# A change to a kernel

A Trainium2 kernel in Tile. Each change is traced through the code before it is run; then its result is given, and at the end why.

## The inputs

From the reference program:

~~~python
D_MODEL = 2048
BATCH = 1
SEQ = 256
DEPTH = 2
MIX_WIDTH = 2048
CONV_WIDTH = 1024
CONV_KERNEL = 31
MOBA_HEADS = 8
MOBA_HEAD_DIM = 128
MOBA_WIDTH = MOBA_HEADS * MOBA_HEAD_DIM
MOBA_BLOCK = 256
MOBA_TOPK = 3
MOBA_QCHUNK = 32
EVEN_IN = 3 * CONV_WIDTH + 4 * MOBA_WIDTH
DSA_HEADS = 16
DSA_HEAD_DIM = 128
DSA_WIDTH = DSA_HEADS * DSA_HEAD_DIM
Q_LORA = 512
KV_LORA = 256
IDX_HEADS = 16
IDX_DIM = 64
DSA_TOPK_MAX = 256
DSA_QCHUNK = 128
ODD_IN = Q_LORA + KV_LORA + IDX_DIM + IDX_HEADS + DSA_WIDTH
N_EVEN = (DEPTH + 1) // 2
N_ODD = DEPTH // 2
EPS = 1e-6
DEPTH_2 = 1
N_DN_HEADS = 8
DN_HEAD_DIM = 128
DN_WIDTH = N_DN_HEADS * DN_HEAD_DIM
N_FOURIER_GROUPS = 8
FOURIER_GROUP_DIM = 128
FOURIER_WIDTH = N_FOURIER_GROUPS * FOURIER_GROUP_DIM
CONV_WIDTH_2 = 5
CHUNK = 64
D_FF = 4 * D_MODEL
N_BRANCHES = 2
SPLIT_SIZES = (DN_WIDTH, DN_WIDTH, DN_WIDTH, DN_WIDTH, FOURIER_WIDTH, 4 * N_DN_HEADS, N_BRANCHES * D_MODEL)
IN_WIDTH = int(sum(SPLIT_SIZES))
def setup_inputs(seed=0):
    out = dict(first_inputs(seed))
    for name, value in second_inputs(seed + 1).items():
        if name != "x":
            out[name + "_2"] = value
    return out
def setup_inputs(seed=0):
    import zlib
    import numpy as np
    out = dict(_drawn_inputs(seed))
    spreads = {}
    factors = {'even_norm': 7.755,
     'even_b_glu': 8.0,
     'even_b_dw': 6.25,
     'even_conv_ln_g': 8.0,
     'even_conv_ln_b': 8.0,
     'even_b_pw': 7.255,
     'odd_norm': 4.294,
     'odd_q_norm': 5.846,
     'odd_kv_norm': 8.0,
     'odd_ik_ln_g': 5.805,
     'odd_ik_ln_b': 6.809,
     'g_mix_2': 4.341,
     'g_dn_head_2': 22.498,
     'g_mlp_2': 12.021,
     'g_final_2': 8.425}
    for name, (base, spread) in spreads.items():
        noise = np.random.default_rng([zlib.crc32(name.encode()), seed]).standard_normal(out[name].shape)
        drawn = base * np.exp(spread * noise) if base else spread * noise
        out[name] = jnp.asarray(drawn.astype(out[name].dtype))
    for name, factor in factors.items():
        out[name] = (out[name] * factor).astype(out[name].dtype)
    return out
~~~

## The kernel

This version passes the check below. Parts that the changes do not touch are left out, as marked.

~~~python
import math
from functools import partial
from contextlib import ExitStack
import numpy as np
import concourse.bass as bass
import concourse.tile as tile
from concourse import mybir
from concourse._compat import with_exitstack
F32 = mybir.dt.float32
F32R = mybir.dt.float32r
BF16 = mybir.dt.bfloat16
AF = mybir.ActivationFunctionType
ALU = mybir.AluOpType
AX = mybir.AxisListType
PSUM = bass.MemoryType.PSUM
P = 128
T = 256
D = 2048
EPS = 1e-6
EPS2 = 128 * EPS * EPS
NEG = -1e30
GONE = -3e38
RK, RB = 2, 5
WK, WB = 2, 3
PACE = 1.4
DB = 7
PACE2 = 0.57
Y1, Y2 = 8, 8
ORD = ((0, 1, 2, 3), (4, 5, 6, 7, 8, 9))
COLS = [
    ("even_norm", 16), ("b_glu", 16), ("b_dw", 8), ("ln_g", 8), ("ln_b", 8), ("b_pw", 8),
    ("odd_norm", 16), ("q_norm", 4), ("kv_norm", 2), ("ik_g", 1), ("ik_b", 1),
    ("final_norm", 16), ("g_mix", 16), ("g_mlp", 16), ("g_head", 1), ("w_dw", 248), ("conv_w", 120),
]
COL_AT = {}
_n = 0
for _k, _w in COLS:
    COL_AT[_k] = (_n, _w)
    _n += _w
NCOLS = _n
@with_exitstack
def body(ctx: ExitStack, tc: tile.TileContext, I, out, stop=None, dbg=None):
    nc = tc.nc
    cst = ctx.enter_context(tc.tile_pool(name="cst", bufs=1))
    wp = ctx.enter_context(tc.tile_pool(name="wp", bufs=3))
    act = ctx.enter_context(tc.tile_pool(name="act", bufs=4))
    tmp = ctx.enter_context(tc.tile_pool(name="tmp", bufs=2))
    pan = ctx.enter_context(tc.tile_pool(name="pan", bufs=2, space=PSUM))
    pms = ctx.enter_context(tc.tile_pool(name="pms", bufs=4, space=PSUM))
    g0 = cst.tile([P, 16], F32, name="g0")
    with tc.high_priority():
        nc.sync.dma_start(g0, I["cols"][:, 0:16])
    cols = cst.tile([P, NCOLS], F32, name="cols")
    nc.gpsimd.dma_start(cols, I["cols"])
    kons = cst.tile([P, 128 + 384], F32, name="kons")
    nc.gpsimd.dma_start(kons, I["kons"])
    ident = kons[:, 0:128]
    cmask = kons[:, 128:512]
    ones = cst.tile([P, P], F32, name="ones")
    nc.vector.memset(ones, 1.0)
    eps = cst.tile([P, 1], F32, name="eps")
    nc.vector.memset(eps, EPS)
    eps2 = cst.tile([P, 1], F32, name="eps2")
    nc.vector.memset(eps2, EPS2)
    def col(name, j, n=1):
        o, _ = COL_AT[name]
        return cols[:, o + j : o + j + n]
    blk = ExitStack()
    b1 = blk.enter_context(tc.tile_pool(name="b1", bufs=1))
    xres = b1.tile([P, 2, D], F32, name="xres")
    def ms(name, tag="ms"):
        return pms.tile([P, 512], F32, name=name, tag=tag, bufs=2)
    def mb(name):
        return ms(name, "mb")
    def ps_panel(name):
        return pan.tile([P, 2, 512], F32, name=name, tag="pan")
    aside, due = [], [0.0]
    def split_w(raw, nk, ncol, name):
        with tc.high_priority():
            hi = wp.tile([P, WK, 512], F32R, name=f"wh_{name}", tag="wh", bufs=WB)
            lo = wp.tile([P, WK, 512], F32R, name=f"wl_{name}", tag="wl", bufs=WB)
            h, l = hi[:, :nk, :ncol], lo[:, :nk, :ncol]
            nc.scalar.copy(h, raw)
            sub = nc.vector.tensor_sub(l, raw, h.bitcast(F32))
        if aside:
            with tc.issue_after(sub.ins):
                due[0] += PACE * nk
                while aside and due[0] >= 1:
                    due[0] -= 1
                    aside.pop(0)()
        if behind:
            with tc.issue_after(sub.ins):
                run_behind(PACE2 * nk)
        return h, l
    behind, paid = [], [0.0]
    def run_behind(us=None):
        paid[0] += us or 0
        while behind and (us is None or paid[0] > 0):
            try:
                paid[0] -= next(behind[0])
            except StopIteration:
                behind.pop(0)
        if not behind:
            paid[0] = 0.0
    def finish_aside():
        while aside:
            aside.pop(0)()
    uid = [0]
    here = [b1]
    def gemm(W, c0, ncol, kts, xs, mode, ps, before=None):
        n = len(kts)
        at = 0
        rk = 2 if before else RK
        for s in range(0, n, rk):
            grp = kts[s : s + rk]
            uid[0] += 1
            if before and s % 4 == 0:
                before(s // 4)
            with tc.high_priority():
                raw = wp.tile([P, RK, 512], F32, name=f"wr_{uid[0]}", tag="wr", bufs=RB)
                nc.sync.dma_start(
                    raw[:, : len(grp), :ncol],
                    W[grp[0] * P : (grp[-1] + 1) * P, c0 : c0 + ncol].rearrange(
                        "(k p) c -> p k c", p=P
                    ),
                )
            for u in range(0, len(grp), WK):
                sub = grp[u : u + WK]
                wh, wl = split_w(raw[:, u : u + len(sub), :ncol], len(sub), ncol, f"{uid[0]}_{u}")
                for k, kt in enumerate(sub):
                    xh, xl = xs(kt)
                    first, last = at == 0, at == n - 1
                    at += 1
                    if mode == "A":
                        for tt in range(2):
                            o = ps[:, tt, :ncol]
                            t0, t1 = tt * P, (tt + 1) * P
                            nc.tensor.matmul(o, xh[:, t0:t1], wh[:, k, :], start=first, stop=False)
                            nc.tensor.matmul(o, xh[:, t0:t1], wl[:, k, :], start=False, stop=False)
                            nc.tensor.matmul(o, xl[:, t0:t1], wh[:, k, :], start=False, stop=last)
                    else:
                        for j in range((ncol + P - 1) // P):
                            m = min(P, ncol - j * P)
                            o = ps[:m, j // 2, (j % 2) * T : (j % 2 + 1) * T]
                            c = slice(j * P, j * P + m)
                            st = first and j % 2 == 0
                            nc.tensor.matmul(o, wh[:, k, c], xh, start=st, stop=False, skip_group_check=True)
                            nc.tensor.matmul(o, wh[:, k, c], xl, start=False, stop=False, skip_group_check=True)
                            nc.tensor.matmul(o, wl[:, k, c], xh, start=False, stop=last, skip_group_check=True)
    def panel_pair(name, dt=F32R, tag="x"):
        h = act.tile([P, 4, T], dt, name=f"{name}h", tag=f"{tag}h")
        l = act.tile([P, 4, T], dt, name=f"{name}l", tag=f"{tag}l")
        return h, l
    def lookup(pairs):
        return lambda kt: (pairs[kt // 4][0][:, kt % 4, :], pairs[kt // 4][1][:, kt % 4, :])
    def split(hi, lo, src):
        nc.scalar.copy(hi, src)
        nc.vector.tensor_sub(lo, src, hi.bitcast(F32))
    def rsqrt_of(o, ss, n, add=EPS):
        uid[0] += 1
        w = ss.shape[1]
        pool = here[0] if w > 2 else tmp
        a = pool.tile([P, w], F32, name=f"rs_{uid[0]}", tag=f"rs{w}", bufs=1 if w > 2 else 2)
        nc.scalar.activation(o, ss, AF.Abs_reciprocal_sqrt, scale=1.0 / n, bias=eps if add == EPS else eps2)
        nc.vector.scalar_tensor_tensor(a, ss, n * add, o, ALU.add, ALU.mult)
        nc.vector.scalar_tensor_tensor(a, a, -0.5 / n, o, ALU.mult, ALU.mult)
        nc.vector.scalar_tensor_tensor(o, a, 1.5, o, ALU.add, ALU.mult)
    def row_bcast(r, name):
        rb = cst.tile([P, 512], F32, name=name, tag="rbc", bufs=2)
        ps = ms(f"{name}_ps")
        for tt in range(2):
            dg = tmp.tile([P, P], F32, name=f"{name}_dg{tt}", tag="dg")
            nc.vector.tensor_scalar(dg, ident, r[:, tt : tt + 1], None, op0=ALU.mult)
            nc.tensor.matmul(ps[:, tt * P : (tt + 1) * P], ones, dg, start=True, stop=True)
        nc.scalar.copy(rb[:, 0:T], ps[:, 0:T])
        nc.scalar.copy(rb[:, T : 2 * T], ps[:, 0:T])
        return rb
    def mul_rows(o, ps, rb):
        with tc.high_priority():
            nc.vector.tensor_tensor(
                o.rearrange("p (a b) t -> p a (b t)", a=2), ps, rb[:, None, :].to_broadcast([P, 2, 512]), op=ALU.mult
            )
# ... lines 183 to 199 left out
    def attend(name, qT, kT, v0, v1, bias, scale):
# ... lines 201 to 203 left out
        S = b1.tile([P, 384], F32, name=f"{name}_S", tag="att_s", bufs=2)
        nc.vector.tensor_add(S, s[:, 0:384], bias)
        m = b1.tile([P, 8], F32, name=f"{name}_m", tag="att_m", bufs=2)
        cut = (slice(0, 128), slice(128, 384))
        for tt in range(2):
            nc.vector.tensor_reduce(m[:, tt : tt + 1], S[:, cut[tt]], AX.X, ALU.max)
# ... lines 210 to 221 left out
        PT = b1.tile([P, 384], F32, name=f"{name}_PT", tag="att_p", bufs=2)
# ... lines 223 to 227 left out
    def out_proj(W, kts, xs, name, gain, res, old=None):
        old = old or (lambda tt, p: res[:, tt, p * 512 : (p + 1) * 512])
        ss = cst.tile([P, 2, 4], F32, name=f"{name}_ss", tag="ss", bufs=2)
        pairs = []
        for p in range(4):
            ps = ps_panel(f"{name}_{p}")
            gemm(W, p * 512, 512, kts, xs, "A", ps)
            c = slice(p * 512, (p + 1) * 512)
            for tt in range(2):
                nc.vector.tensor_add(res[:, tt, c], ps[:, tt, :], old(tt, p))
                sq = tmp.tile([P, 512], BF16, name=f"{name}_sq{p}{tt}", tag="sq")
                nc.scalar.activation(sq, res[:, tt, c], AF.Square, accum_out=ss[:, tt, p : p + 1])
            pr = panel_pair(f"{name}_x{p}")
            transposed_pair(pr, [res[:, 0, c], res[:, 1, c]], gain, 4 * p, 4)
            pairs.append(pr)
        return pairs, ss
    def rstd_of(ss, name, n=D):
        t = cst.tile([P, 2], F32, name=f"{name}_sum", tag="rsum", bufs=2)
        r = cst.tile([P, 2], F32, name=f"{name}_r", tag=f"{name}_r")
        nc.vector.tensor_reduce(t, ss, AX.X, ALU.add)
        rsqrt_of(r, t, n)
        return r
    def done(name, srcs):
        if stop == name:
            for o, s in srcs:
                nc.sync.dma_start(o, s)
            return True
        return False
    start = ExitStack()
    e0 = start.enter_context(tc.tile_pool(name="ev0", bufs=1))
    xp = []
    acc = e0.tile([P, 4, T], F32, name="sumsq")
    def load_x(p):
        raw = e0.tile([P, 4, T], F32, name=f"xraw{p}", tag="xraw", bufs=4)
        pr = panel_pair(f"x0_{p}")
        with tc.high_priority():
            nc.sync.dma_start(raw, I["xT"][:, 4 * p : 4 * p + 4, :])
            for j in range(4):
                g = g0[:, 4 * p + j : 4 * p + j + 1]
                nc.scalar.activation(pr[0][:, j, :], raw[:, j, :], AF.Copy, scale=g)
                nc.vector.scalar_tensor_tensor(
                    pr[1][:, j, :], raw[:, j, :], g, pr[0][:, j, :].bitcast(F32), ALU.mult, ALU.subtract
                )
        xp.append(pr)
        if p == 0:
            nc.scalar.activation(acc, raw, AF.Square)
        else:
            sq = e0.tile([P, 4, T], F32, name=f"xsq{p}", tag="xsq", bufs=2)
            nc.scalar.activation(sq, raw, AF.Square)
            nc.gpsimd.tensor_add(acc, acc, sq)
    K16 = list(range(16))
    xs = lookup(xp)
# ... lines 280 to 284 left out
    rb = cst.tile([P, 512], F32, name="ev_rb", tag="rbc", bufs=2)
    rsqrt_of(rb[:, 0:T], ps[:, 0:T], D)
    nc.scalar.copy(rb[:, T : 2 * T], rb[:, 0:T])
    rt = cst.tile([P, 2], F32, name="ev_rt")
# ... lines 289 to 294 left out
    with tc.tile_pool(name="ev", bufs=2) as ev:
        W = I["even_w_in"]
        u, cacc = [], []
        def tap(o, i, w):
            nc.vector.scalar_tensor_tensor(o, i, col("w_dw", w), o, ALU.mult, ALU.add)
        for p in range(2):
            ps = ps_a0 if p == 0 else ps_panel(f"aval{p}")
            if p:
                gemm(W, p * 512, 512, K16, xs, "B", ps)
            uv = ev.tile([P, 4, T], F32, name=f"u{p}", tag="u")
# ... lines 305 to 307 left out
            sg = ev.tile([P, 4, T], F32, name=f"sg{p}", tag="sg", bufs=1)
# ... lines 309 to 311 left out
            for j in range(4):
                nc.vector.scalar_tensor_tensor(
                    uv[:, j, :], uv[:, j, :], col("b_glu", 4 * p + j), sg[:, j, :], ALU.add, ALU.mult
                )
            u.append(uv)
            ca = ev.tile([P, 4, T], F32, name=f"ca{p}", tag="ca")
            for j in range(4):
# ... lines 319 to 322 left out
            for s in range(1, 31):
                for j in range(4):
                    aside.append(partial(tap, ca[:, j, s:], uv[:, j, : T - s], (4 * p + j) * 31 + 30 - s))
            cacc.append(ca)
        q, k, v, ag = [], [], [], []
        for lst, c0, nm in ((q, 3072, "q"), (k, 4096, "k")):
            for p in range(2):
                ps = ps_panel(f"e{nm}{p}")
                gemm(W, c0 + p * 512, 512, K16, xs, "B", ps)
                t = ev.tile([P, 4, T], F32, name=f"e{nm}_{p}", tag=f"e{nm}")
                mul_rows(t, ps, rb)
                lst.append(t)
        for p in range(2):
            ps = ps_panel(f"ev{p}")
            gemm(W, 5120 + p * 512, 512, K16, xs, "A", ps)
            t = ev.tile([P, 2, 512], F32, name=f"ev_{p}", tag="evv")
            for tt in range(2):
                nc.scalar.activation(t[:, tt, :], ps[:, tt, :], AF.Copy, scale=rt[:, tt : tt + 1])
            v.append(t)
        for tt in range(2):
            tc.keep_in_program_order(nc.sync.dma_start(xres[:, tt, :], I["x"][tt * P : (tt + 1) * P, :]))
# ... lines 344 to 350 left out
        for p in range(2):
            ps = ps_panel(f"agate{p}")
            gemm(W, 2048 + p * 512, 512, K16, xs, "B", ps)
            t = ev.tile([P, 4, T], F32, name=f"ag_{p}", tag="ag")
            mul_rows(t, ps, rb)
            nc.scalar.activation(t, t, AF.Silu)
            ag.append(t)
        finish_aside()
        cps = ms("ln_mu")
        for c in range(8):
            nc.tensor.matmul(cps[:, 0:T], ones, cacc[c // 4][:, c % 4, :], start=c == 0, stop=c == 7)
        mu = ev.tile([P, T], F32, name="ln_mu_sb", tag="mu", bufs=1)
# ... lines 363 to 370 left out
        rl = ev.tile([P, T], F32, name="ln_r", tag="mu", bufs=1)
        rsqrt_of(rl, vps[:, 0:T], 1024)
        cp = []
        for p in range(2):
# ... lines 375 to 380 left out
            ch = ev.tile([P, 4, T], F32R, name=f"ch{p}", tag="ek")
            cl = ev.tile([P, 4, T], F32R, name=f"cl{p}", tag="u")
            split(ch, cl, ca)
            cp.append((ch, cl))
        yp = [None] * 4
        for p in range(2):
            ps = ps_panel(f"bgate{p}")
            gemm(W, 6144 + p * 512, 512, K16, xs, "B", ps)
            t = ev.tile([P, 4, T], F32, name=f"bg_{p}", tag="sg", bufs=1)
# ... lines 390 to 392 left out
            yp[2 + p] = panel_pair(f"y0_{2 + p}", tag="y")
            split(*yp[2 + p], q[p])
        cs = lookup(cp)
        for p in range(2):
# ... lines 397 to 403 left out
            yp[p] = panel_pair(f"y0_{p}", tag="y")
            split(*yp[p], ag[p])
    xp, ss = out_proj(I["even_w_out"], K16[8:] + K16[:8], lookup(yp), "eo", lambda kt: col("odd_norm", kt), xres)
    if done("x1", [(out[tt * P : (tt + 1) * P, :], xres[:, tt, :]) for tt in range(2)]):
# ... lines 408 to 412 left out
    with tc.tile_pool(name="od", bufs=2) as od:
        W = I["odd_w_in"]
        ps = ps_panel("cq")
        gemm(W, 0, 512, K16, xs, "A", ps)
        st = od.tile([P, 24], F32, name="od_st", tag="st", bufs=1)
        def rms_scale(ps, c0, n, at):
            for tt in range(2):
                sq = tmp.tile([P, 512], BF16, name=f"lsq{at}{tt}", tag="sq")
                nc.scalar.activation(
                    sq[:, :n], ps[:, tt, c0 : c0 + n], AF.Square, scale=rt[:, tt : tt + 1],
                    accum_out=st[:, at + tt : at + tt + 1],
                )
            rsqrt_of(st[:, at + 2 : at + 4], st[:, at : at + 2], n)
            nc.vector.tensor_mul(st[:, at + 2 : at + 4], st[:, at + 2 : at + 4], rt)
            return st[:, at + 2 : at + 4]
        r = rms_scale(ps, 0, 512, 0)
        lat = od.tile([P, 2, 512], F32, name="cqn", tag="ok")
        for tt in range(2):
            nc.vector.tensor_scalar(lat[:, tt, :], ps[:, tt, :], r[:, tt : tt + 1], None, op0=ALU.mult)
        cqp = (od.tile([P, 4, T], F32R, name="cqh", tag="cqh", bufs=1),
               od.tile([P, 4, T], F32R, name="cql", tag="cql", bufs=1))
# ... lines 434 to 437 left out
        lat2 = od.tile([P, 2, 384], F32, name="ckvn", tag="ov")
        for tt in range(2):
            nc.vector.tensor_scalar(lat2[:, tt, 0:256], ps[:, tt, 0:256], r[:, tt : tt + 1], None, op0=ALU.mult)
        kvp = (od.tile([P, 2, T], F32R, name="kvh", tag="kvh", bufs=1),
               od.tile([P, 2, T], F32R, name="kvl", tag="kvl", bufs=1))
        iw = od.tile([P, 2, 16], F32, name="iw", tag="iw", bufs=1)
# ... lines 444 to 465 left out
        ikT = od.tile([P, T], F32, name="ikT", tag="ikT", bufs=1)
# ... lines 467 to 470 left out
        for p in range(2):
            ps = ps_panel(f"iq{p}")
            gemm(I["odd_w_iq"], p * 512, 512, [0, 1, 2, 3], cqs, "B", ps)
            t = od.tile([P, 4, T], F32, name=f"iq_{p}", tag="oq")
            nc.scalar.copy(t.rearrange("p (a b) t -> p a (b t)", a=2), ps)
            iq.append(t)
        sc = od.tile([P, 384], F32, name="sc", tag="sc", bufs=1)
        for h in range(16):
            t = iq[h // 8][:, (h % 8) // 2, :]
            b = (h % 2) * 64
            ps = (ms if h % 2 else mb)(f"ix{h}")
            nc.tensor.matmul(ps[:, 0:128], t[b : b + 64, 0:128], ikT[b : b + 64, 0:128], start=True, stop=True)
            nc.tensor.matmul(ps[:, 128:384], t[b : b + 64, 128:256], ikT[b : b + 64, :], start=True, stop=True)
            rl = b1.tile([P, 384], F32, name=f"rl{h}", tag="att_s", bufs=2)
            nc.scalar.activation(rl, ps[:, 0:384], AF.Relu)
            prev = cmask if h == 0 else sc
            for tt, c in ((0, slice(0, 128)), (1, slice(128, 384))):
                nc.vector.scalar_tensor_tensor(
                    sc[:, c], rl[:, c], iw[:, tt, h : h + 1], prev[:, c], ALU.mult, ALU.add
                )
        m8 = od.tile([P, 2, 8], F32, name="m8", tag="m8", bufs=1)
        for _ in range(8):
            for tt, c in ((0, slice(0, 128)), (1, slice(128, 384))):
                nc.vector.max(out=m8[:, tt, :], in_=sc[:, c])
                nc.vector.match_replace(out=sc[:, c], in_to_replace=m8[:, tt, :], in_values=sc[:, c], imm_value=GONE)
# ... lines 496 to 498 left out
        for p in range(4):
            ps = ps_panel(f"og{p}")
            gemm(W, 848 + p * 512, 512, K16, xs, "B", ps)
            t = od.tile([P, 4, T], F32, name=f"og_{p}", tag="sg", bufs=4)
            mul_rows(t, ps, rb)
            nc.scalar.activation(t, t, AF.Silu)
            sg.append(t)
        yp = []
        for p in range(4):
            ps = ps_panel(f"oq{p}")
            gemm(I["odd_w_qb"], p * 512, 512, [0, 1, 2, 3], cqs, "B", ps)
            q = od.tile([P, 4, T], F32, name=f"oq_{p}", tag="oq")
# ... lines 511 to 513 left out
            k = od.tile([P, 4, T], F32, name=f"ok_{p}", tag="ok")
# ... lines 515 to 517 left out
            v = od.tile([P, 2, 512], F32, name=f"ov_{p}", tag="ov")
            nc.scalar.copy(v, ps)
            pr = panel_pair(f"y1_{p}", tag="y")
            for j in range(4):
                o = attend(
# ... lines 523 to 525 left out
                nc.vector.tensor_mul(sg[p][:, j, :], o, sg[p][:, j, :])
                split(pr[0][:, j, :], pr[1][:, j, :], sg[p][:, j, :])
            yp.append(pr)
    mid = blk.enter_context(tc.tile_pool(name="mid", bufs=1))
    fnb = mid.tile([P, D], F32, name="fnb")
    nc.gpsimd.dma_start(fnb, I["final_norm"].partition_broadcast(P))
    fgm = cst.tile([P, 16], F32, name="fgm")
    nc.vector.tensor_mul(fgm, col("final_norm", 0, 16), col("g_mix", 0, 16))
# ... lines 534 to 537 left out
    dr = ctx.enter_context(tc.tile_pool(name="dr", bufs=1, space=bass.MemoryType.DRAM))
    x2d = dr.tile([P, 2, D], F32, name="x2d")
    rf = rstd_of(ss, "fin1")
    ss = cst.tile([P, 2, 4], F32, name="x2_ss", tag="ss", bufs=2)
    for p in range(4):
        c = slice(p * 512, (p + 1) * 512)
        for tt in range(2):
            nc.vector.scalar_tensor_tensor(xres[:, tt, c], xres[:, tt, c], rf[:, tt : tt + 1], fnb[:, c], ALU.mult, ALU.mult)
            sq = tmp.tile([P, 512], BF16, name=f"x2_sq{p}{tt}", tag="sq")
            nc.scalar.activation(sq, xres[:, tt, c], AF.Square, accum_out=ss[:, tt, p : p + 1])
        nc.gpsimd.dma_start(x2d[:, :, c], xres[:, :, c])
    r2 = rstd_of(ss, "mix")
    rt = cst.tile([P, 2], F32, name="b2_rt")
# ... lines 551 to 554 left out
    gated = dr.tile([8, P, 4, T], F32, name="gated")
    zd = dr.tile([2, P, 4, T], F32, name="zd")
    with tc.tile_pool(name="b2", bufs=1) as b2:
        here[0] = b2
        W = I["w_in_2"]
        k2 = b2.tile([P, 896], F32, name="k2")
        nc.gpsimd.dma_start(k2, I["kons2"][:, 0:896])
        tri = [k2[:, 0:384], k2[:, 384:768]]
        lv = [k2[:, 768:832], k2[:, 832:896]]
        k2r = b2.tile([P, 6, P], F32R, name="k2r")
        stage = b2.tile([P, 512], F32, name="k2_in", tag="ef", bufs=2)
        nc.gpsimd.dma_start(stage, I["kons2"][:, 896:1408])
        nc.scalar.copy(k2r[:, 0:4, :].rearrange("p a c -> p (a c)"), stage)
        nc.scalar.copy(k2r[:, 4, :], ones)
        nc.scalar.copy(k2r[:, 5, :], ident)
        strict, after = [k2r[:, 0, :], k2r[:, 1, :]], [k2r[:, 2, :], k2r[:, 3, :]]
        ones_r, ident_r = k2r[:, 4, :], k2r[:, 5, :]
        B, GS = 32, P * P + P
        scr = [dr.tile([16 * GS], F32, name=f"scr{i}") for i in range(3)]
        as_mats = lambda t: t.rearrange("(g e) -> g e", e=GS)[:, 0 : P * P].rearrange("g (p c) -> p g c", c=P)
        as_blocks = lambda t: t.rearrange("(n e) -> n e", e=GS // 4)[:, 0 : B * P].rearrange("n (j c) -> n j c", c=P)[:, :, 0:B]
        zero = b2.tile([P, 4, T], F32, name="zero", tag="pre", bufs=2).rearrange("p a t -> p (a t)")
        nc.gpsimd.memset(zero, 0.0)
        for t in scr[1:]:
            for c0 in range(0, 16 * GS // P, 688):
                nc.gpsimd.dma_start(t.rearrange("(p c) -> p c", p=P)[:, c0 : c0 + 688], zero[:, 0:688])
        adt = b2.tile([P, 32], F32, name="adt")
        nc.gpsimd.dma_start(adt, I["adt"].partition_broadcast(P))
        lnb = b2.tile([P, 2, 16], F32, name="lnb")
        dech = b2.tile([P, 2, 16], F32R, name="dech")
        decl = b2.tile([P, 2, 16], F32, name="decl")
        def ef(name, shape=(P, 512), dt=F32):
            return b2.tile(list(shape), dt, name=name, tag="ef", bufs=2)
        def de(name, shape=(P, 512)):
            return b2.tile(list(shape), F32, name=name, tag="de", bufs=4)
        def dslot(name, dt=F32):
            return b2.tile([P, 4, T], dt, name=name, tag="d", bufs=DB)
        def projected(c0, name):
            ps = ps_panel(name)
            gemm(W, c0, 512, K16, xs, "B", ps)
            pre = b2.tile([P, 4, T], F32, name=f"{name}_pre", tag="pre", bufs=2)
            mul_rows(pre, ps, rb)
            return pre
        def convolved(c0, ft0, name):
            pre = projected(c0, name)
            cv = dslot(f"{name}_cv")
            for j in range(4):
                nc.scalar.activation(cv[:, j, :], pre[:, j, :], AF.Copy, scale=col("conv_w", (ft0 + j) * 5 + 2))
            for s in (0, 1, 3, 4):
                o = s - 2
                a, b = max(0, -o), T - max(0, o)
                for j in range(4):
                    nc.vector.scalar_tensor_tensor(
                        cv[:, j, a:b], pre[:, j, a + o : b + o], col("conv_w", (ft0 + j) * 5 + s), cv[:, j, a:b],
                        ALU.mult, ALU.add,
                    )
            nc.scalar.activation(cv, cv, AF.Silu)
            return cv
        def decays():
# ... lines 614 to 621 left out
            w = b2.tile([P, 6, 2, 32], F32, name="soft")
# ... lines 623 to 636 left out
            ea = b2.tile([P, 16], F32, name="ealog")
# ... lines 638 to 640 left out
            )
            split(dech, decl, c[:, :, 0:16])
        def delta(hf, q, k, v):
            n = f"d{hf}"
            yt = lambda name, tag: act.tile([P, 4, T], F32, name=name, tag=tag)
# ... lines 646 to 655 left out
            kn = b2.tile([P, 4, 8], F32, name=f"{n}_kn", tag="kn", bufs=2)
# ... lines 657 to 665 left out
            V = dslot(f"{n}_V").rearrange("p a (b c) -> p (a b c)", b=2).rearrange("p (t f) -> p t f", t=2)
            for tt in range(2):
# ... lines 668 to 670 left out
                for h in range(4):
                    c = slice(h * P, (h + 1) * P)
                    nc.scalar.activation(V[:, tt, c], ps[:, c], AF.Copy, scale=w[:, 4 * tt + h : 4 * tt + h + 1])
                yield 1.0
            Rd = [b2.tile([P, 4, 384], F32, name=f"{n}_R{d}", tag="R", bufs=2) for d in range(2)]
            Aw = [b2.tile([P, 4, 384], F32, name=f"{n}_A{d}", tag="A", bufs=2) for d in range(2)]
            diag = [Rd[0][:, :, 128:384], Rd[1][:, :, 0:256]]
            diag = [t.rearrange("p h (u c) -> p h u c", u=2) for t in diag]
            off = [Rd[0][:, :, 0:128], Rd[1][:, :, 256:384]]
            cuts = ((slice(0, 256), slice(256, 384)), (slice(0, 128), slice(128, 384)))
            for h in range(4):
                G = de(f"{n}_G{h}")
                H = de(f"{n}_H{h}")
                for t, o in ((k, G), (q, H)):
# ... lines 685 to 690 left out
                    for jt in range(2):
                        c = slice(jt * T, (jt + 1) * T)
                        nc.scalar.activation(o[:, c], ps[:, c], AF.Copy, scale=s_[:, 4 * jt + h : 4 * jt + h + 1])
                    yield 0.6
                for d in range(2):
                    hd = d * 8 + 4 * hf + h
                    cut = cuts[d]
                    gm = []
                    for w in (dech.bitcast(F32), decl):
                        g = b2.tile([P, 384], F32R, name=f"{n}_gm{h}{d}{len(gm)}", tag="gm", bufs=3)
                        for tt in range(2):
                            nc.scalar.activation(g[:, cut[tt]], tri[d][:, cut[tt]], AF.Copy, scale=w[:, tt, hd : hd + 1])
                        gm.append(g)
                        yield 0.5
                    ps = mb(f"{n}_D{h}{d}")
                    far, at, dg = (
                        (slice(256, 384), slice(0, 128), slice(128, 384)) if d == 0
                        else (slice(0, 128), slice(256, 384), slice(0, 256))
                    )
                    for g in gm:
                        nc.tensor.matmul(ps[:, 0:384], strict[d], g, start=g is gm[0], stop=False, skip_group_check=True)
                    for g in gm:
                        nc.tensor.matmul(ps[:, at], ones_r, g[:, far], start=False, stop=False, skip_group_check=True)
                    nc.tensor.matmul(
# ... lines 715 to 717 left out
                    F = de(f"{n}_F{h}{d}", (P, 384))
                    for tt in range(2):
                        nc.scalar.activation(F[:, cut[tt]], ps[:, cut[tt]], AF.Exp, bias=lnb[:, tt, hd : hd + 1])
                    c = slice(d * P, d * P + 384)
                    nc.vector.tensor_mul(Rd[d][:, h, :], F, G[:, c])
                    nc.vector.tensor_mul(Aw[d][:, h, :], F, H[:, c])
                    yield 0.7
            o = dslot(f"{n}_o")
            nc.scalar.activation(o, q, AF.Square, scale=(P * EPS) ** 0.5)
            yield 1.0
            mats = [as_mats(t) for t in scr]
            for d in range(2):
                for u in range(2):
                    nc.gpsimd.dma_start(mats[0][:, d * 8 + u : (d + 1) * 8 : 2, :], diag[d][:, :, u, :])
            flat = lambda t: t.rearrange("p a t -> p (a t)")
            N, S, U = flat(yt(f"{n}_N", "yh")), flat(yt(f"{n}_S", "yl")), flat(yt(f"{n}_U", "yh"))
            sq3 = lambda t, a=0, b=64: t[a:b, :].rearrange("p (j i) -> p j i", j=B)
            nc.gpsimd.dma_start(sq3(N, 0, 32), as_blocks(scr[0])[0:32])
            nc.gpsimd.dma_start(sq3(U, 32, 64), as_blocks(scr[0])[32:64])
            nc.vector.tensor_copy(sq3(N, 32, 64), sq3(U, 32, 64).rearrange("p j i -> p i j"))
            nc.gpsimd.memset(S[0:64, :], 0.0)
            nc.gpsimd.memset(S[0:64, 0 : B * B : B + 1], 1.0)
            yield Y1
            N3, S3, U3 = sq3(N), sq3(S), sq3(U)
# ... lines 742 to 749 left out
            for t, lo, hi in ((scr[1], S, U), (scr[2], U, S)):
                nc.gpsimd.dma_start(as_blocks(t)[0:32], sq3(lo, 0, 32))
                nc.gpsimd.dma_start(as_blocks(t)[32:64], sq3(hi, 32, 64))
            yield 1.1
            X, Tr = [], []
            for d in range(2):
                for lst, m, tag in ((X, mats[1], "yh"), (Tr, mats[2], "yl")):
                    t = flat(yt(f"{n}_{tag}{d}", tag)).rearrange("p (g c) -> p g c", c=P)
                    nc.gpsimd.dma_start(t, m[:, d * 8 : (d + 1) * 8, :])
                    lst.append(t)
            yield Y2
            four = lambda t: t.rearrange("p (g c) -> p g c", c=P)
            eight = lambda t: t.rearrange("p (g c) -> p g c", c=64)
            pairs_ = lambda t: t.rearrange("p g (w x c) -> p g w x c", w=2, x=2)
            for d in range(2):
# ... lines 765 to 771 left out
                Z = flat(yt(f"{n}_Z{d}", "yl")).rearrange("p (g c) -> p g c", c=P)
                nc.gpsimd.memset(pairs_(Z)[:, :, :, 1 - x, :], 0.0)
                nc.vector.tensor_tensor(
                    pairs_(Z)[:, :, :, x, :], eight(zp).rearrange("p g (w c) -> p g w c", w=2),
# ... lines 776 to 779 left out
                for g in range(8):
                    nc.tensor.matmul(
                        eight(xp_)[:, g, :], Z[:, g, :], pairs_(X[d])[:, g, :, 1 - x, :], start=True, stop=True
                    )
                s, a0 = slice(64 * d, 64 * d + 64), (0, 96)[d]
                tp_ = mb(f"{n}_tz{d}")
                t8 = tp_[:, 0:256].rearrange("p (g c) -> p g c", c=32)
# ... lines 787 to 791 left out
                v4 = pairs_(X[d])[:, :, :, 1 - x, :]
                nc.vector.tensor_tensor(v4, v4, eight(xp_).rearrange("p g (w c) -> p g w c", w=2), op=ALU.subtract)
                yield 1.0
                r = slice(64 * (1 - d), 64 * (1 - d) + 64)
                zp = mb(f"{n}_z2{d}")
                for g in range(8):
                    nc.tensor.matmul(
                        eight(zp)[r, g, :], R8(g)[s, r], Tr[d][s, g, s], start=True, stop=True
                    )
                Z2 = flat(yt(f"{n}_Y{d}", "yl")).rearrange("p (g c) -> p g c", c=P)
                nc.scalar.copy(Z2[r, :, 0:64], eight(zp)[r])
                yield 0.5
                xp_ = mb(f"{n}_x2{d}")
                for g in range(8):
                    nc.tensor.matmul(
                        eight(xp_)[s, g, :], Z2[r, g, 0:64], X[d][r, g, r], start=True, stop=True
                    )
                nc.vector.tensor_tensor(X[d][s, :, r], X[d][s, :, r], eight(xp_)[s], op=ALU.subtract)
                yield 0.6
            Ws = []
            for d in range(2):
                ws = [None, None]
                for step in range(2):
                    tt = step if d == 0 else 1 - step
                    src = V[:, tt, :]
                    if step:
                        yp_ = mb(f"{n}_y{d}")
                        for h in range(4):
                            nc.tensor.matmul(
                                four(yp_)[:, h, :], off[d][:, h, :], four(ws[1 - tt])[:, h, :], start=True, stop=True
                            )
                        src = ef(f"{n}_v{d}")
                        nc.vector.tensor_tensor(src, V[:, tt, :], yp_, op=ALU.subtract)
                        yield 0.6
                    wp_ = mb(f"{n}_w{d}{tt}")
                    for h in range(4):
                        nc.tensor.matmul(
                            four(wp_)[:, h, :], X[d][:, 2 * h + tt, :], src[:, h * P : (h + 1) * P], start=True, stop=True
                        )
                    ws[tt] = de(f"{n}_W{d}{tt}")
                    nc.scalar.copy(ws[tt], wp_)
                    yield 0.5
                Ws.append(ws)
            for a in range(2):
                ps = mb(f"{n}_O{a}")
                for e in range(2):
                    h = 2 * a + e
                    oc = ps[:, e * T : (e + 1) * T]
                    o0, o1 = oc[:, 0:128], oc[:, 128:256]
                    jobs = (
                        (0, 0, o1, Aw[0][:, h, 0:128]),
                        (0, 0, o0, Aw[0][:, h, 128:256]),
                        (0, 1, o1, Aw[0][:, h, 256:384]),
                        (1, 0, o0, Aw[1][:, h, 0:128]),
                        (1, 1, o1, Aw[1][:, h, 128:256]),
                        (1, 1, o0, Aw[1][:, h, 256:384]),
                    )
                    for i, (d, tt, dst, rhs) in enumerate(jobs):
                        nc.tensor.matmul(
                            dst, Ws[d][tt][:, h * P : (h + 1) * P], rhs, start=e == 0 and i == 0, stop=i == 5,
                            skip_group_check=True,
                        )
                sq = ef(f"{n}_osq{a}")
                nc.scalar.activation(sq, ps, AF.Square, scale=P ** -0.5)
                yield 0.6
                sp = mb(f"{n}_oss{a}")
                nc.tensor.matmul(sp, ones, sq, start=True, stop=False)
                nc.tensor.matmul(
                    sp, ones, o[:, 2 * a : 2 * a + 2, :].rearrange("p a t -> p (a t)"), start=False, stop=True
                )
                r = ef(f"{n}_or{a}")
                rsqrt_of(r, sp, 1, EPS2)
                nc.vector.scalar_tensor_tensor(
                    o[:, 2 * a : 2 * a + 2, :].rearrange("p a t -> p (a t)"), ps, col("g_head", 0), r, ALU.mult, ALU.mult
                )
                yield 2.6
            os_.append(o)
        def gate(p):
            g = projected(5152 + p * 512, f"g{p}")
            nc.scalar.activation(g, g, AF.Sigmoid)
            nc.gpsimd.dma_start(gated[p], g)
        def zgate(p):
            z = projected(3072 + p * 512, f"z{p}")
            nc.scalar.activation(z, z, AF.Silu)
            nc.gpsimd.dma_start(zd[p], z)
        os_ = []
        for hf in range(2):
            q = convolved(hf * 512, 4 * hf, f"q{hf}")
            k = convolved(1024 + hf * 512, 8 + 4 * hf, f"k{hf}")
            v = convolved(2048 + hf * 512, 16 + 4 * hf, f"v{hf}")
            if hf == 0:
                decays()
            behind.append(delta(hf, q, k, v))
            for p in ORD[hf]:
                (gate if p < 8 else lambda p: zgate(p - 8))(p)
        run_behind()
        dft = []
        for nm, tag, b, c in (("t", "A", 2, slice(0, 1024)), ("d", "gm", 3, slice(1024, 1280))):
            n = c.stop - c.start
            src = b2.tile([P, n], F32, name=f"dft_{nm}", tag="pre", bufs=2)
            nc.gpsimd.dma_start(src, I["dft"][:, c])
            pr = [b2.tile([P, n], F32R, name=f"dft_{nm}{i}", tag=tag, bufs=b) for i in range(2)]
            split(*pr, src)
            dft.append(pr)
        def thrice(o, a, b, start, stop):
            nc.tensor.matmul(o, a[0], b[0], start=start, stop=False)
            nc.tensor.matmul(o, a[0], b[1], start=False, stop=False)
            nc.tensor.matmul(o, a[1], b[0], start=False, stop=stop)
        def fourier(p, f):
            pr = (dslot(f"fr{p}h", F32R), dslot(f"fr{p}l", F32R))
            for g in range(4):
                xc = ms(f"xc{p}{g}")
                X2 = [ef(f"X2{p}{g}{i}", dt=F32R) for i in range(2)]
                for tt in range(2):
                    c = slice(tt * T, (tt + 1) * T)
                    thrice(xc[:, c], [t[:, g, tt * P : (tt + 1) * P] for t in f], dft[1], True, True)
                    r = rt[:, tt : tt + 1]
                    nc.scalar.activation(X2[0][:, c], xc[:, c], AF.Copy, scale=r)
                    nc.vector.scalar_tensor_tensor(X2[1][:, c], xc[:, c], r, X2[0][:, c].bitcast(F32), ALU.mult, ALU.subtract)
                fo = mb(f"fo{p}{g}")
                for i in range(4):
                    c = slice(i * P, (i + 1) * P)
                    thrice(
                        fo[:, 0:T], [t[:, c] for t in X2], [t[:, i * T : (i + 1) * T] for t in dft[0]], i == 0, i == 3
                    )
                split(pr[0][:, g, :], pr[1][:, g, :], fo[:, 0:T])
            frp.append(pr)
        fs, frp, opp = [], [], []
        for p in range(2):
            ps = ps_panel(f"f{p}")
            gemm(W, 4096 + p * 512, 512, K16, xs, "B", ps)
            f = [b2.tile([P, 4, T], F32R, name=f"f{p}_{i}", tag=("R", "pre")[p], bufs=2) for i in range(2)]
            a, b = (t.rearrange("p (a b) t -> p a (b t)", a=2) for t in f)
            split(a, b, ps)
            fs.append(f)
        fourier(0, fs[0])
        for p in range(2):
            z = act.tile([P, 4, T], F32, name=f"z{p}_back", tag="yh")
            nc.sync.dma_start(z, zd[p])
            nc.vector.tensor_mul(os_[p], os_[p], z)
            pr = panel_pair(f"op{p}")
            split(*pr, os_[p])
            opp.append(pr)
        yp = []
        for p in range(4):
            t = []
            for i, (w, pairs, nm) in enumerate((("w_dn_up_2", opp, "a"), ("w_fourier_2", frp, "f"))):
                ps = ps_panel(f"y{nm}{p}")
                gemm(I[w], p * 512, 512, list(range(8)), lookup(pairs), "B", ps)
                if (p, i) == (0, 0):
                    fourier(1, fs[1])
                g = b2.tile([P, 4, T], F32, name=f"gb{nm}{p}", tag="pre", bufs=2)
                nc.sync.dma_start(g, gated[4 * i + p])
                nc.vector.tensor_tensor(
                    g.rearrange("p (a b) t -> p a (b t)", a=2), ps, g.rearrange("p (a b) t -> p a (b t)", a=2), op=ALU.mult
                )
                t.append(g)
            nc.vector.tensor_add(t[0], t[0], t[1])
            pr = panel_pair(f"y2_{p}", tag="y")
            split(*pr, t[0])
            yp.append(pr)
        if stop == "mix":
            return
    mp = ctx.enter_context(tc.tile_pool(name="mp", bufs=1))
    xres = mp.tile([P, 2, D], F32, name="xres2")
    def old_x(tt, p):
        if tt == 0:
            old_x.t = mp.tile([P, 2, 512], F32, name=f"x2_{p}", tag="x2", bufs=2)
            nc.sync.dma_start(old_x.t, x2d[:, :, p * 512 : (p + 1) * 512])
        return old_x.t[:, tt, :]
    xp, ss = out_proj(I["w_o_2"], K16, lookup(yp), "wo", lambda kt: col("g_mlp", kt), xres, old_x)
    if done("x3", [(out[tt * P : (tt + 1) * P, :], xres[:, tt, :]) for tt in range(2)]):
        return
    xs = lookup(xp)
    rm = rstd_of(ss, "mlp")
    rm2 = cst.tile([P, 2], F32, name="rm2")
    nc.vector.tensor_mul(rm2, rm, rm)
    def up(g, p):
        n = f"u{g}{p}"
        ps = ps_panel(n)
        gemm(I["w_mlp_up_2"], (4 * g + p) * 512, 512, K16, xs, "B", ps)
        r = mp.tile([P, 4, T], F32, name=f"{n}_r", tag="relu", bufs=2)
        nc.scalar.activation(r.rearrange("p (a b) t -> p a (b t)", a=2), ps, AF.Relu)
        nc.vector.tensor_mul(r, r, r)
        if g % 2 == 0:
            pr = panel_pair(n, tag="y")
        else:
            pr = (mp.tile([P, 4, T], F32R, name=f"{n}h", tag="hh", bufs=4),
                  mp.tile([P, 4, T], F32R, name=f"{n}l", tag="hl", bufs=4))
        split(*pr, r)
        return pr
    fs = cst.tile([P, 2, 4], F32, name="fs", tag="ss", bufs=2)
    def down(g, p, hs):
        ps = ps_panel(f"dn{g}{p}")
        base = 16 * g
        gemm(I["w_mlp_down_2"], p * 512, 512, [base + i for i in range(16)], lambda kt: hs(kt - base), "A", ps)
        c = slice(p * 512, (p + 1) * 512)
        for tt in range(2):
            nc.vector.scalar_tensor_tensor(
                xres[:, tt, c], ps[:, tt, :], rm2[:, tt : tt + 1], xres[:, tt, c], ALU.mult, ALU.add
            )
            if g == 3:
                sq = tmp.tile([P, 512], BF16, name=f"fsq{p}{tt}", tag="sq")
                nc.scalar.activation(sq, xres[:, tt, c], AF.Square, accum_out=fs[:, tt, p : p + 1])
    cur = [up(0, p) for p in range(4)]
    for g in range(4):
        nxt = []
        for p in range(4):
            if g < 3:
                nxt.append(up(g + 1, p))
            down(g, p, lookup(cur))
        cur = nxt
    r = rstd_of(fs, "last")
    for p in range(4):
        c = slice(p * 512, (p + 1) * 512)
        gb = mp.tile([P, 512], F32, name=f"gf_bc{p}", tag="gf", bufs=4)
        nc.gpsimd.dma_start(gb, I["g_final"][c].partition_broadcast(P))
        for tt in range(2):
            nc.vector.scalar_tensor_tensor(xres[:, tt, c], xres[:, tt, c], r[:, tt : tt + 1], gb, ALU.mult, ALU.mult)
            nc.sync.dma_start(out[tt * P : (tt + 1) * P, c], xres[:, tt, c])
def _consts():
    ident = np.eye(P)
    i = np.arange(P)[:, None]
    j = np.arange(256)[None, :]
    m0 = np.where(j[:, :128] <= i, 0.0, NEG)
    m1 = np.where(j <= i + 128, 0.0, NEG)
    kons = np.concatenate([ident, m0, m1], axis=1)
    c = np.arange(P)[None, :]
    iu, il, one = (i <= c) * 1.0, (i >= c) * 1.0, np.ones((P, P))
    half = np.arange(64)[None, :] // 32 * 2
    l0, l1 = (i // 32 == half + 1) * 1.0, (i // 32 == half) * 1.0
# ... lines 1023 to 1031 left out
    angd = 2 * np.pi * (np.outer(d, d) % P) / P
    dft = np.concatenate([ct[0], st[0], ct[1], st[1], np.cos(angd), np.sin(angd)], axis=1)
    return {k: np.ascontiguousarray(v, dtype=np.float32) for k, v in (("kons", kons), ("kons2", kons2), ("dft", dft))}
def layouts(inp):
    a = {k: np.asarray(v) for k, v in inp.items()}
# ... lines 1037 to 1063 left out
def kernel(**inputs):
# ... lines 1065 to 1068 left out
    aps = {
        k: nc.dram_tensor(f"in_{k}", v.shape, mybir.dt.from_np(v.dtype), kind="ExternalInput").ap()
        for k, v in arrays.items()
    }
    out = nc.dram_tensor("out_0", (1, T, D), F32, kind="ExternalOutput").ap()
# ... lines 1074 to 1078 left out
~~~

## The check

Each version is built for the chip and then run in the instruction-level simulator with its race detector on. The run must end, and the outputs must be finite and agree with the reference within bounds. A version can fail by a data race, a semaphore race, a deadlock, NaN or inf, wrong values, a read of memory that it has not written, or a refusal by the build. The simulator fills memory that was never written with NaN and refuses most reads of bytes that still belong to an earlier tile. Tile gives a tile its slot at its first write; tiles of one tag take their slots in the order in which the code first writes them, while other ready work may be reordered; a deadlock over slots is found when the kernel is built.

## Change 1, to the kernel above

~~~diff
--- before.py
+++ after.py
@@ -24,7 +24,7 @@
 WK, WB = 2, 3
 PACE = 1.4
 DB = 7
-PACE2 = 0.57
+PACE2 = 0.6
 Y1, Y2 = 8, 8
 ORD = ((0, 1, 2, 3), (4, 5, 6, 7, 8, 9))
 COLS = [
@@ -884,15 +884,6 @@
             behind.append(delta(hf, q, k, v))
             for p in ORD[hf]:
                 (gate if p < 8 else lambda p: zgate(p - 8))(p)
-        run_behind()
-        dft = []
-        for nm, tag, b, c in (("t", "A", 2, slice(0, 1024)), ("d", "gm", 3, slice(1024, 1280))):
-            n = c.stop - c.start
-            src = b2.tile([P, n], F32, name=f"dft_{nm}", tag="pre", bufs=2)
-            nc.gpsimd.dma_start(src, I["dft"][:, c])
-            pr = [b2.tile([P, n], F32R, name=f"dft_{nm}{i}", tag=tag, bufs=b) for i in range(2)]
-            split(*pr, src)
-            dft.append(pr)
         def thrice(o, a, b, start, stop):
             nc.tensor.matmul(o, a[0], b[0], start=start, stop=False)
             nc.tensor.matmul(o, a[0], b[1], start=False, stop=False)
@@ -920,10 +911,22 @@
         for p in range(2):
             ps = ps_panel(f"f{p}")
             gemm(W, 4096 + p * 512, 512, K16, xs, "B", ps)
-            f = [b2.tile([P, 4, T], F32R, name=f"f{p}_{i}", tag=("R", "pre")[p], bufs=2) for i in range(2)]
+            if p:
+                f = [b2.tile([P, 4, T], F32R, name=f"f{p}_{i}", tag="pre", bufs=2) for i in range(2)]
+            else:
+                f = [dslot(f"f{p}_{i}", F32R) for i in range(2)]
             a, b = (t.rearrange("p (a b) t -> p a (b t)", a=2) for t in f)
             split(a, b, ps)
             fs.append(f)
+        run_behind()
+        dft = []
+        for nm, tag, b, c in (("t", "A", 2, slice(0, 1024)), ("d", "gm", 3, slice(1024, 1280))):
+            n = c.stop - c.start
+            src = b2.tile([P, n], F32, name=f"dft_{nm}", tag="R", bufs=2)
+            nc.gpsimd.dma_start(src, I["dft"][:, c])
+            pr = [b2.tile([P, n], F32R, name=f"dft_{nm}{i}", tag=tag, bufs=b) for i in range(2)]
+            split(*pr, src)
+            dft.append(pr)
         fourier(0, fs[0])
         for p in range(2):
             z = act.tile([P, 4, T], F32, name=f"z{p}_back", tag="yh")
~~~

### Trace

1. The hunks, in order.
- `PACE2` goes from 0.57 to 0.6. It changes where `delta` steps are traced among the weight groups.
- `run_behind()` and the `dft` loads are removed from their place after the gates.
- `f` for p=0 moves from tag "R" to `dslot`, tag "d", 7 slots. For p=1 it stays on "pre", 2 slots.
- `run_behind()` and `dft` return after the two `f` products. The staging tile `src` moves from "pre" to "R", 2 slots.

2. Pace. A 16-tile `gemm` pays 16 × 0.6 = 9.6 units. `delta(0)` gets 4 gates plus the 3 convolutions of hf=1, so 67.2 units. `delta(1)` gets 6 gates, 57.6 units, and now two `f` products as well, 76.8 in all. Part of the generator is left out, so its exact end cannot be stated. `run_behind()` with `us` None exhausts whatever remains, whichever position tracing has reached.

3. Is anything from the generator used before its end? `os_.append(o)` is its last act, and `os_[p]` is read in the `z{p}_back` loop, below the moved `run_behind()`. `delta(0)` sits at `behind[0]` and is exhausted before `delta(1)`, so `os_` keeps its order. `dft` is a closure of `fourier`, and it is bound before `fourier(0, fs[0])`. This closes for names.

4. Tag "d": can eight tiles be needed at once? The sequence is q0, k0, v0, V0, o0, q1, k1, v1, V1, o1, with f0_0 and f0_1 inserted somewhere after v1, then fr0h, fr0l, fr1h, fr1l.
By the `f0` split, 7 products have paid 67.2 units. The visible yields up to `o` are 2 × 1.0 for V, 4 heads × (1.2 + 2 × 1.7) = 18.4, and 1.0, which is 21.4 plus hidden ones. So o1 normally precedes f0.
Live at f0 are then o0, o1, V1 and the two f tiles: 5 of 7. q1 has its last printed read in `nc.scalar.activation(o, q, AF.Square, ...)`, and k1 in the G loop, both traced earlier.

5. The bad placements of the same tag are tested too.
If f0 came right after v1, o0, q1, k1, v1, f0_0, f0_1 make 6 and V1 makes 7. o1 then follows v1's release, which the V loop gives as far as it is printed.
If f0 came after V1 and before o1, o0, q1, k1, V1, f0_0, f0_1 make 6 and o1 is the seventh.
If f0 came just after o1 with q1 and k1 still held, the total is again 7. No placement needs an eighth slot.

6. The rest of "d". After the drain, o0, o1, two f0 and two fr0 make 6. By `fourier(1, fs[1])`, f0 has been read by `fourier(0)` and o0, o1 by `split(*pr, os_[p])`, so fr1 fits beside fr0. The longest-lived pair, fr0, is consumed by the `w_fourier_2` products.

7. Tag "pre". The z gates' tiles end with `nc.gpsimd.dma_start(zd[p], z)`, which needs nothing from `delta`. f1_0 and f1_1 take both slots and stay until `fourier(1, fs[1])`. Does anything need "pre" in between? `src` did before and now does not. The first `gb` is written after `fourier(1, ...)` in the code at (0, 0). Leaving `src` on "pre" after f1 would have blocked, and `tag="R"` avoids exactly that.

8. Tag "R". Rd[0] and Rd[1] of `delta(1)` hold both slots until the `off` matmuls and the `diag` stores, all traced before `src`. `src` needs 4096 bytes and then 1024, and R slots are 4 × 384 × 4 = 6144. Its writer is the DMA from `I["dft"]`, and `split(*pr, src)` reads it. "A" and "gm" keep their sizes and follow the whole generator as before.

9. Can `issue_after` close a cycle through the new products? Delta's Vector work is placed behind `sub.ins` of f0 or f1. That subtraction needs only the weight tile and its wh/wl slots. The products need `xs`, pan slots and weights. f0 and f1 occupy one pan slot each, which `delta` does not use in its printed lines. f0's split has free "d" slots by step 4, and f1's has "pre" by step 7. No edge returns to later delta work.

10. Legality. `dslot(..., F32R)` is [P, 4, T] as before, ScalarE and VectorE read the panel from PSUM and write SBUF, and `split` gives Vector one PSUM input and one SBUF input. PSUM pools are untouched. The Trainium skill's PSUM page warns that two engines on one bank at once collide. The panels stay separate tiles from the `ms`/`mb` tiles of `delta`, in other pools, so tracing them together shares no bank.

11. Values. f0 and f1 compute from `xs`, independent of `delta`, and opp's `xh`/`xl` tiles follow the last read of `xs`. The arithmetic is the same in another order.

12. Forecast. The riskiest access is f0's first write in tag "d" while `delta(1)` is unfinished. The count of at most 7 against `DB = 7` closes it. No fault was met, so the version should pass, with the unprinted lines of `delta` as the remaining uncertainty.

Verdict before the run: it passes the check (chance of passing: 87 in 100).

### Result

The version passed the check.

## Why change 1 passed

A near version deadlocked:

~~~text
DeadlockException: Deadlock detected!
Tile dft_t_13879 (needed by I-13880, InstDMACopy from kernel.py::923) is waiting for a slot of tag 'pre' of pool 'b2' (bufs=2); all of that tag's slots are held by f1_0_13875, f1_1_13876.
Tile wh_443_0_14350 (needed by I-14352, InstTensorCopy from kernel.py::83) is waiting for a slot of tag 'wh' of pool 'wp' (bufs=3); all of that tag's slots are held by wh_440_0_14260, wh_441_0_14290, wh_442_0_14320.
Tile wr_448_14511 (needed by I-14512, InstDMACopy from kernel.py::121) is waiting for a slot of tag 'wr' of pool 'wp' (bufs=5); all of that tag's slots are held by wr_443_14348, wr_444_14387, wr_445_14417, wr_446_14447, wr_447_14477.
[cut]
~~~

From that version to this one:

~~~diff
--- before.py
+++ after.py
@@ -912,5 +912,8 @@
             ps = ps_panel(f"f{p}")
             gemm(W, 4096 + p * 512, 512, K16, xs, "B", ps)
-            f = [b2.tile([P, 4, T], F32R, name=f"f{p}_{i}", tag=("R", "pre")[p], bufs=2) for i in range(2)]
+            if p:
+                f = [b2.tile([P, 4, T], F32R, name=f"f{p}_{i}", tag="pre", bufs=2) for i in range(2)]
+            else:
+                f = [dslot(f"f{p}_{i}", F32R) for i in range(2)]
             a, b = (t.rearrange("p (a b) t -> p a (b t)", a=2) for t in f)
             split(a, b, ps)
@@ -920,5 +923,5 @@
         for nm, tag, b, c in (("t", "A", 2, slice(0, 1024)), ("d", "gm", 3, slice(1024, 1280))):
             n = c.stop - c.start
-            src = b2.tile([P, n], F32, name=f"dft_{nm}", tag="pre", bufs=2)
+            src = b2.tile([P, n], F32, name=f"dft_{nm}", tag="R", bufs=2)
             nc.gpsimd.dma_start(src, I["dft"][:, c])
             pr = [b2.tile([P, n], F32R, name=f"dft_{nm}{i}", tag=tag, bufs=b) for i in range(2)]
~~~

The version holds because `f1` can keep both "pre" slots while the DFT tables load elsewhere. `f1_0` and `f1_1` are released only by `fourier(1, fs[1])`. That call uses `dft`, so tables loaded below `f1` cannot be staged on the two "pre" slots.

The near version wrote `tag="pre"` for `src`. Its message shows `dft_t_13879` waiting on "pre", held by `f1_0_13875, f1_1_13876`. That closes a cycle: the table waits for `f1`, and `f1` waits for a reader of the table. The waits on `wh` and `wr` are likely the weight stream backing up behind it.

`tag="R"` for `src` breaks the cycle. It needs its partner line: with `f0` still on "R", both slots would stay held until `fourier(0, fs[0])`, which also needs `dft` (not run). `f = [dslot(f"f{p}_{i}", F32R) for i in range(2)]` moves `f0` to "d", where o0, o1, `f0` and `fr0` make 6 of `DB = 7`. "R" is then left to `Rd`, whose readers `run_behind()` traces before `src`.

The rule, from the message and code: a tile waits when all of its tag's slots are held, so its holders' last readers must not all depend on it.

On a chip. No chip run of this version is shown, and a pass in the simulator leaves that open.

The trace in hindsight. The forecast was right. Step 7 decided it, "Leaving `src` on "pre" after f1 would have blocked", and the near version's message confirms it; steps 4 to 6 and 8 close the "d" and "R" side. The recount gives 9.6, 67.2, 76.8, 21.4 and 6144 bytes as stated. Step 8 leaves unsaid that `f0` on "R" would have blocked `src` in turn. Steps 2, 4, 5 and 9 rest partly on unprinted lines of `delta`; the pass settles their doubt about slots for this build and the order of tracing it took.

To carry over. When a table load is moved below tiles whose last reader needs that table, check for each tag it uses that its slots are not all held by those tiles; check the tag that the displaced tiles move to as well.
